# A change to a kernel

A Trainium2 kernel in raw Bass for eight cores. Each change is traced through the code before it is run; then its result is given, and at the end why.

## The inputs

From the reference program:

~~~python
D_MODEL = 1024
BATCH = 1
SEQ = 1024
DEPTH = 1
MIX_WIDTH = D_MODEL
ATTN_WIDTH = MIX_WIDTH // 2
POOL_WIDTH = MIX_WIDTH - ATTN_WIDTH
N_DIFF_HEADS = 4
DIFF_HEAD_DIM = ATTN_WIDTH // N_DIFF_HEADS // 2
DIFF_V_DIM = 2 * DIFF_HEAD_DIM
POOL_WINDOWS = (2, 4, 8, 16)
N_POOL_GROUPS = len(POOL_WINDOWS)
POOL_GROUP_DIM = POOL_WIDTH // N_POOL_GROUPS
IN_WIDTH = 3 * ATTN_WIDTH + POOL_WIDTH
FF_MULTIPLE = 256
D_FF = ((8 * D_MODEL + 3 * FF_MULTIPLE - 1) // (3 * FF_MULTIPLE)) * FF_MULTIPLE
Q_BLOCK = 128
NORM_EPS = 1e-5
kernel_name = "hymba_diffattn_multiscale_pool_block"
_drawn_inputs = setup_inputs
def setup_inputs(seed: int = 0) -> dict:
    key = jax.random.key(seed)
    ks = jax.random.split(key, 14)
    f32 = jnp.float32
    def nrm(k, shape, fan_in):
        return jax.random.normal(k, shape, f32) * (fan_in ** -0.5)
    def gain(k, shape):
        return 1.0 + 0.02 * jax.random.normal(k, shape, f32)
    return {
        "x": jax.random.normal(ks[0], (BATCH, SEQ, D_MODEL), f32),
        "norm1_g": gain(ks[1], (DEPTH, D_MODEL)),
        "w_in": nrm(ks[2], (DEPTH, D_MODEL, IN_WIDTH), D_MODEL),
        "lam_qk": 0.1 * jax.random.normal(ks[3], (DEPTH, 4, DIFF_HEAD_DIM), f32),
        "subln_g": gain(ks[4], (DEPTH, DIFF_V_DIM)),
        "pool_w": nrm(ks[5], (DEPTH, N_POOL_GROUPS, POOL_GROUP_DIM, POOL_GROUP_DIM), POOL_GROUP_DIM),
        "pool_scale": gain(ks[6], (DEPTH, POOL_WIDTH)),
        "w_out": nrm(ks[7], (DEPTH, MIX_WIDTH, D_MODEL), MIX_WIDTH),
        "norm2_g": gain(ks[8], (DEPTH, D_MODEL)),
        "w_gate": nrm(ks[9], (DEPTH, D_MODEL, D_FF), D_MODEL),
        "w_up": nrm(ks[10], (DEPTH, D_MODEL, D_FF), D_MODEL),
        "w_down": nrm(ks[11], (DEPTH, D_FF, D_MODEL), D_FF),
        "final_g": gain(ks[12], (D_MODEL,)),
    }
def setup_inputs(seed=0):
    import zlib
    import numpy as np
    out = dict(_drawn_inputs(seed))
    spreads = {}
    factors = {'lam_qk': 8.0, 'subln_g': 5.884, 'pool_scale': 5.288, 'norm2_g': 5.004, 'final_g': 2.894}
    for name, (base, spread) in spreads.items():
        noise = np.random.default_rng([zlib.crc32(name.encode()), seed]).standard_normal(out[name].shape)
        drawn = base * np.exp(spread * noise) if base else spread * noise
        out[name] = __import__('jax').numpy.asarray(drawn.astype(out[name].dtype))
    for name, factor in factors.items():
        out[name] = (out[name] * factor).astype(out[name].dtype)
    return out
~~~

## The kernel

This version passes the check below. Parts that the changes do not touch are left out, as marked.

~~~python
import math
from contextlib import ExitStack
import numpy as np
import concourse.bass as bass
from concourse import mybir
F32 = mybir.dt.float32
F32R = mybir.dt.float32r
ALU = mybir.AluOpType
ACT = mybir.ActivationFunctionType
CORES = 8
P = 128
BANK = 512
KIB = 1024
SEQ = D = 1024
HD = 64
H = G = 4
FF = 2816
NT = SEQ // P
KD = D // P
HALF = SEQ // 2
ATTN = H * P
POOL_WINDOWS = (2, 4, 8, 16)
NORM_EPS = 1e-5
LAMBDA_INIT = 0.8 - 0.6 * math.exp(-0.3 * 0)
SCALE = HD ** -0.5
MASKED = -1.0e30
LOWEST = -3.0e38
DMA_SCRATCH = 1024
RUNS = 4
RUN = P // RUNS
STRETCH = SEQ // RUNS
HALO = max(POOL_WINDOWS)
SEEN = HALO + RUN
OWN = RUNS * SEEN
OTILE = OWN // 2
SPLIT = 6
FC = 256
NCH = FF // FC
FB = FC // P
GU_SLOTS, DN_SLOTS, DN_HIGH = 5, 4, 3
def hybrid_block(nc, x_all, x_cols, x_own, x_res, w_q, w_k01, w_k23, w_v, w_u, w_out, w_gu, w_dn, g1_col, g2, gf, lam,
                 subln_col, pool_w, pscale_col, q_pos, k_pos, inv_count, out):
    with ExitStack() as ctx:
        def sem(name):
            return ctx.enter_context(nc.semaphore(name))
        def at(name, offset, shape, dt=F32):
            return nc.alloc_sbuf_tensor_at(name, [P, *shape], dt, offset=offset)
        RA = 2 * KIB
        RB = RA + 64 * KIB
        RC = RB + 64 * KIB
        RD = RC + 32 * KIB
        RE = RD + 28 * KIB
        RF = RE + 16 * KIB
# ... lines 54 to 80 left out
        sq_junk = [at("sq_junk0", RD, [D]), at("sq_junk1", RD + 4 * KIB, [D])]
        kpos = at("kpos", RD + 8 * KIB, [SEQ])
        xo_junk_v = at("xo_junk_v", RD + 12 * KIB, [D])
        xo = at("xo", RD + 16 * KIB, [2, D])
        xo_junk = at("xo_junk", RD + 24 * KIB, [D])
        attT_hi = at("attT_hi", RD, [SPLIT, H, P], F32R)
        attT_late = at("attT_late", RD + 12 * KIB, [NT - SPLIT, H, P])
        attT_lo = at("attT_lo", RD + 16 * KIB, [SPLIT, H, P], F32R)
        x2 = at("x2", RD + 24 * KIB, [D])
        k_at = [RD, RD + 4 * KIB, RC + 16 * KIB, RC + 20 * KIB]
        kT = [at(f"kT{h}", o, [SEQ]) for h, o in enumerate(k_at)]
        wq = at("wq", RE, [H, KD, P])
        wu = [at(f"wu{g}", RE + g * 4 * KIB, [KD, P]) for g in range(G)]
        wv = at("wv", RE, [KD, ATTN])
        h2n = at("h2n", RE, [D])
        h2T_hi = at("h2T_hi", RE + 4 * KIB, [KD, P], F32R)
        h2T_lo = at("h2T_lo", RE + 8 * KIB, [KD, P], F32R)
        y_out = at("y_out", RE + 12 * KIB, [D])
        mask = at("mask", RF, [SEQ])
        g2_row = at("g2_row", RF, [D])
        gf_row = at("gf_row", RF, [D])
        rs_row = at("rs_row", RF + 4 * KIB, [SEQ])
        qT = at("qT", RF + 8 * KIB, [H, P])
        mix_hi = at("mix_hi", RF + 4 * KIB, [KD, P], F32R)
        mix_lo = at("mix_lo", RF + 8 * KIB, [KD, P], F32R)
        inv_cnt = at("inv_cnt", RF + 12 * KIB, [G, P])
        ident = at("ident", RF + 14 * KIB, [P])
        small = [RF + 14 * KIB + 512]
        def tiny(name, n):
            offset, small[0] = small[0], small[0] + 32 * -(-n // 8)
            return at(name, offset, [n])
        g1c, pscale, sub_gain = tiny("g1c", KD), tiny("pscale", G), tiny("sub_gain", 2)
# ... lines 113 to 134 left out
        PS = ctx.enter_context(nc.psum_tensor("PS", [P, 8, BANK], F32))
        def bank(b):
            return PS[:, b, :]
        K_BANK = {(0, 0): 0, (0, 1): 1, (1, 0): 2, (1, 1): 3, (2, 0): 4, (2, 1): 5, (3, 0): 4, (3, 1): 5}
        XO_BANK, Q_BANK, S_BANK, T_BANK = 4, 6, 0, 6
        RS_BANK, U_BANK = (7, 5), (4, 5)
        Y_BANK, AT_BANK, A_BANK, H2_BANK, GU_BANK, FT_BANK = 7, 6, 2, 6, 2, 4
        WARM_BANK = 7
        def k_done(h, half):
            return 2 * h + half + 1
        def rooted(t):
            return 1 if t < 4 else 2 if t < 6 else 3
        WO_PARTS = (slice(4, 6), slice(0, 2), slice(2, 4), slice(6, 8))
        LAST_PARTS = (slice(0, HALF), slice(HALF, HALF + 256), slice(HALF + 256, D))
        def out_cols(cols):
            return PS[:, cols.start // BANK, cols.start % BANK:(cols.stop - 1) % BANK + 1]
        def runs(ap):
            return ap.rearrange("p (r n) -> p r n", r=RUNS)
        def u_cols(g):
            return slice(HALO - POOL_WINDOWS[g], SEEN)
# ... lines 155 to 161 left out
        wv_here, x2_here, g2_here, gf_here = sem("wv_here"), sem("x2_here"), sem("g2_here"), sem("gf_here")
        wo_here = [sem(f"wo_here{i}") for i in range(4)]
        gu_here = [[sem(f"gu_here{s}_{i}") for i in range(2)] for s in range(GU_SLOTS)]
        dn_here = [sem(f"dn_here{s}") for s in range(DN_SLOTS)]
        ident_set, mhalf_set, poolc, dvec = sem("ident_set"), sem("mhalf_set"), sem("poolc"), sem("dvec")
        sq_o, sq_o_v, pow_o, xon_ready, xo_mm, hto_a, hto_v = (
            sem("sq_o"), sem("sq_o_v"), sem("pow_o"), sem("xon_ready"), sem("xo_mm"), sem("hto_a"), sem("hto_v"))
        sq_x, pow_x, rs_mm, rs_row_ready = sem("sq_x"), sem("pow_x"), sem("rs_mm"), sem("rs_row_ready")
        xt_hi, xt_lo, hn_hi, hn_lo, hn_late = sem("xt_hi"), sem("xt_lo"), sem("hn_hi"), sem("hn_lo"), sem("hn_late")
        q_mm, qt_ready, u_mm, u_ready = sem("q_mm"), sem("qt_ready"), sem("u_mm"), sem("u_ready")
        lam_ready, lam_a, mask_ready = sem("lam_ready"), sem("lam_a"), sem("mask_ready")
        wk_hi, wk_lo, k_mm, kt_ready = sem("wk_hi"), sem("wk_lo"), sem("k_mm"), sem("kt_ready")
        s_mm, s_read, nb_ready, exp_done, att_ready = (
            sem("s_mm"), sem("s_read"), sem("nb_ready"), sem("exp_done"), sem("att_ready"))
        res_ready, y_mm, y_hi, y_lo = sem("res_ready"), sem("y_mm"), sem("y_hi"), sem("y_lo")
        t_mm, t_hi, t_lo = sem("t_mm"), sem("t_hi"), sem("t_lo")
        z_mm, z_even, z_odd, a_mm = sem("z_mm"), sem("z_even"), sem("z_odd"), sem("a_mm")
        sq_a, sq_a_v, ms_a_ready, pow_a, an_ready, at_mm, at_hi, at_lo = (
            sem("sq_a"), sem("sq_a_v"), sem("ms_a_ready"), sem("pow_a"), sem("an_ready"), sem("at_mm"), sem("at_hi"), sem("at_lo"))
        wo_hi, wo_lo, o_mm = sem("wo_hi"), sem("wo_lo"), sem("o_mm")
        x2_ready, sq_2, pow_2, h2_ready = sem("x2_ready"), sem("sq_2"), sem("pow_2"), sem("h2_ready")
# ... lines 183 to 188 left out
        y_ready = [sem(f"y_ready{i}") for i in range(2)]
        def halves(i):
            return slice(i * HALF, (i + 1) * HALF)
        def block_cols(i):
            return slice(i * P, (i + 1) * P)
        def xt_part(n):
            return (0, halves(n)) if n < 2 else (n - 1, slice(0, SEQ))
# ... lines 196 to 198 left out
            def load_xt(n):
                k, cols = xt_part(n)
                sp.dma_start(xT_raw[:, k, cols], x_cols[k, :, cols]).then_inc(xt_here[n], 16)
            def load_wk01(i):
                ks = slice(2 * i, 2 * i + 2)
                sp.dma_start(wk01_raw[:, ks, :], w_k01[:, ks, :]).then_inc(wk_here[i], 16)
            def load_wk23(h):
                sp.dma_start(wk23_raw[h - 2][:, :, :], w_k23[h - 2]).then_inc(wk_here[2 + h], 16)
            def load_x(t):
                sp.dma_start(xn[:, t, :], x_all[t * P:(t + 1) * P, :]).then_inc(x_here[t], 16)
            def load_wq(h):
                sp.dma_start(wq[:, h, :, :], w_q[:, h, :, :]).then_inc(wq_here[h], 16)
# ... lines 211 to 244 left out
            def load_gu(c):
                if c >= GU_SLOTS:
                    sp.wait_ge(gu_mm, c - GU_SLOTS + 1)
                for i in range(2):
                    ks = slice(4 * i, 4 * i + 4)
                    sp.dma_start(gu_raw[c % GU_SLOTS][:, ks, :], w_gu[c, :, ks, :]).then_inc(gu_here[c % GU_SLOTS][i], 16)
            def load_dn(c):
                if c >= DN_SLOTS:
                    sp.wait_ge(d_mm, c - DN_SLOTS + 1)
                sp.dma_start(dn_raw[c % DN_SLOTS][:, :, :], w_dn[c]).then_inc(dn_here[c % DN_SLOTS], 16)
# ... lines 255 to 278 left out
        def _(gp):
            chain = [0]
            def link(ins):
                chain[0] += 1
                ins.then_inc(poolc, 1)
                gp.wait_ge(poolc, chain[0])
# ... lines 285 to 288 left out
            gp.wait_ge(mhalf_set, 1)
            def root(ss, ms, rs, n, done, rows=slice(0, P)):
                link(nc.gpsimd.tensor_scalar(ms, ss, 1.0 / n, NORM_EPS, ALU.mult, ALU.add))
                nc.gpsimd.tensor_tensor(rs, ms, mhalf[rows, 0:ms.shape[-1]], ALU.pow).then_inc(done, 1)
            rows = slice(0, OTILE)
            gp.wait_ge(sq_o, 1)
# ... lines 295 to 301 left out
            def root_parts(parts, ready, ss, ms, rs, done):
                gp.wait_ge(ready, 1)
                link(nc.gpsimd.tensor_scalar(ms[:, 0:1], ss[:, 0:1], NORM_EPS, None, ALU.add))
                for i in range(1, parts):
                    gp.wait_ge(ready, i + 1)
                    link(nc.gpsimd.tensor_tensor(ms[:, i:i + 1], ms[:, i - 1:i], ss[:, i:i + 1], ALU.add))
                nc.gpsimd.tensor_tensor(rs[:, 0:1], ms[:, parts - 1:parts], mhalf[:, 0:1], ALU.pow).then_inc(done, 1)
# ... lines 309 to 311 left out
        def _(act):
            nc.scalar.preload_act_table_set("natural_log_exp_and_others")
            def high_wk01(i):
                ks = slice(2 * i, 2 * i + 2)
                act.wait_ge(wk_here[i], 16)
                nc.scalar.copy(wk01_high[:, ks, :], wk01_raw[:, ks, :]).then_inc(wk_hi, 1)
            def high_wk23(h):
                act.wait_ge(wk_here[2 + h], 16)
                nc.scalar.copy(wk23_high[h - 2][:, :, :], wk23_raw[h - 2][:, :, :]).then_inc(wk_hi, 1)
            def high_xt(n):
                k, cols = xt_part(n)
                act.wait_ge(xt_here[n], 16)
                nc.scalar.activation(xT_hi[:, k, cols], xT_raw[:, k, cols], ACT.Copy, scale=g1c[:, k:k + 1]).then_inc(xt_hi, 1)
            def square_x(t):
                act.wait_ge(x_here[t], 16)
                if t >= 2:
                    act.wait_ge(sq_x, t - 1)
                nc.scalar.activation(sq_junk[t % 2][:, :], xn[:, t, :], ACT.Square, accum_out=ss_x[:, t:t + 1]).then_inc(sq_x, 1)
            def high_h(t):
                act.wait_ge(pow_x, rooted(t))
                nc.scalar.activation(xn_hi[:, t, :], xn[:, t, :], ACT.Copy, scale=rs_x[:, t:t + 1]).then_inc(hn_hi, 1)
            def copy_rs(i):
                act.wait_ge(rs_mm, i + 1)
                nc.scalar.copy(rs_row[:, halves(i)], bank(RS_BANK[i])).then_inc(rs_row_ready, 1)
            def copy_q(first, last):
                act.wait_ge(q_mm, last + 1)
                nc.scalar.copy(qT[:, first:last + 1, :], bank(Q_BANK)[:, first * P:(last + 1) * P].rearrange(
                    "p (h c) -> p h c", c=P)).then_inc(qt_ready, last + 1 - first)
            def exps(h):
                for r in range(2):
                    i = 2 * h + r
                    act.wait_ge(nb_ready, i + 1)
                    nc.scalar.activation(prob[:, h % 2, r, :], prob[:, h % 2, r, :], ACT.Exp, bias=nbias[:, i:i + 1],
                                         scale=SCALE, accum_out=lsum[:, i:i + 1]).then_inc(exp_done, 1)
            def high_t(h):
                if h == 0:
                    act.wait_ge(s_mm, 2)
                for b in range(2):
                    act.wait_ge(t_mm, 2 * h + b + 1)
                    blocks = bank(T_BANK + b).rearrange("p (n c) -> p n c", c=P)
                    n = min(SPLIT - 4 * b, 4)
                    nc.scalar.copy(attT_hi[:, 4 * b:4 * b + n, h, :], blocks[:, 0:n, :]).then_inc(t_hi, 1)
                    if n < 4:
                        nc.scalar.copy(attT_late[:, :, h, :], blocks[:, n:4, :]).then_inc(t_hi, 1)
            def copy_u(g):
                act.wait_ge(u_mm, g + 1)
                b, i = divmod(g, 2)
                seen = u_cols(g)
                nc.scalar.copy(runs(uT[b][:, i, :])[:, :, seen],
                               runs(bank(U_BANK[b])[:, i * OWN:(i + 1) * OWN])[:, :, seen]).then_inc(u_ready, 1)
            def high_y():
                act.wait_ge(y_mm, 1)
                act.wait_ge(pool_here, 32)
                for g in range(G):
                    nc.scalar.activation(mix_hi[:, H + g, :], bank(Y_BANK)[:, block_cols(g)], ACT.Copy,
                                         scale=pscale[:, g:g + 1]).then_inc(y_hi, 1)
# ... lines 368 to 385 left out
                    k = 2 * b + i
                    nc.scalar.activation(hTo[:, k, :], bank(XO_BANK + b)[:, i * OWN:(i + 1) * OWN], ACT.Copy,
                                         scale=g1c[:, k:k + 1]).then_inc(hto_a, 1)
            for t in range(4, NT):
                square_x(t)
            high_h(0)
            copy_rs(0)
            copy_rs(1)
            copy_q(0, 0)
            high_h(1)
            act.wait_ge(lam_ready, 1)
            nc.scalar.activation(lam_exp[:, :], lam_sum[:, :], ACT.Exp).then_inc(lam_a, 1)
            copy_q(1, 1)
            exps(0)
            high_wk23(3)
            high_h(2)
            exps(1)
            copy_q(2, 3)
            high_h(3)
            high_t(0)
            high_h(4)
            exps(2)
            high_h(5)
            high_t(1)
            copy_u(0)
            exps(3)
            copy_u(1)
            copy_u(2)
            high_t(2)
            copy_u(3)
            high_t(3)
            def high_wo(i):
                act.wait_ge(wo_here[i], 16)
                if i == 3:
                    act.wait_ge(y_mm, 1)
                nc.scalar.copy(wo_high[:, WO_PARTS[i], :], wo_raw[:, WO_PARTS[i], :]).then_inc(wo_hi, 1)
            def high_gu(c, i):
                ks = slice(4 * i, 4 * i + 4)
                act.wait_ge(gu_here[c % GU_SLOTS][i], 16 * (c // GU_SLOTS + 1))
                if c < 2:
                    act.wait_ge(z_mm, KD)
                else:
                    act.wait_ge(gu_mm, c - 1)
                nc.scalar.copy(gu_high[c % 2][:, ks, :], gu_raw[c % GU_SLOTS][:, ks, :]).then_inc(gu_hi, 1)
            nc.scalar.preload_act_table_set("silu_and_others")
            for d in range(0, KD, 2):
# ... lines 432 to 436 left out
            def high_dn(c):
                act.wait_ge(dn_here[c % DN_SLOTS], 16 * (c // DN_SLOTS + 1))
                if c == 0:
                    act.wait_ge(z_mm, KD)
                elif c < DN_HIGH:
                    act.wait_ge(o_mm, 2)
                else:
                    act.wait_ge(d_mm, c - DN_HIGH + 1)
                nc.scalar.copy(dn_high[c % DN_HIGH][:, :, :], dn_raw[c % DN_SLOTS][:, :, :]).then_inc(dn_hi, 1)
            high_gu(0, 0)
            act.wait_ge(a_mm, 1)
# ... lines 448 to 455 left out
            def high_h2(i):
                act.wait_ge(h2_mm, i + 1)
                nc.scalar.copy(h2T_hi[:, 4 * i:4 * i + 4, :],
                               bank(H2_BANK + i).rearrange("p (n c) -> p n c", c=P)).then_inc(h2_hi, 1)
            def square_x2(i):
                act.wait_ge(x2_ready, i + 1)
                nc.scalar.activation(y_out[:, halves(i)], x2[:, halves(i)], ACT.Square, scale=D ** -0.5,
                                     accum_out=ss_2[:, i:i + 1]).then_inc(sq_2, 1)
# ... lines 464 to 470 left out
            def silu(c):
                act.wait_ge(gu_mm, c + 1)
                if c >= 2:
                    act.wait_ge(gated_ready, c - 1)
                nc.scalar.activation(silu_g[:, c % 2, :], bank(GU_BANK + c % 2)[:, 0:FC], ACT.Silu,
                                     scale=rs_2[:, 0:1]).then_inc(silu_done, 1)
            def high_act(c):
                act.wait_ge(ft_mm, c + 1)
                if c >= 2:
                    act.wait_ge(d_mm, c - 1)
                nc.scalar.copy(act_hi[:, c % 2, :], bank(FT_BANK + c % 2)[:, 0:FC]).then_inc(act_hi_ready, 1)
# ... lines 482 to 496 left out
            act.wait_ge(y_gain, len(LAST_PARTS))
            nc.scalar.activation(y_out[:, halves(1)], y_out[:, halves(1)], ACT.Copy, scale=rs_3[:, 0:1]).then_inc(y_ready[1], 1)
        @block.vector
        def _(ve):
            chain = [0]
            def link(ins):
                chain[0] += 1
                ins.then_inc(dvec, 1)
                ve.wait_ge(dvec, chain[0])
            def low_wk01(i):
                ks = slice(2 * i, 2 * i + 2)
                ve.wait_ge(wk_hi, i + 1)
                nc.vector.tensor_tensor(wk01_low[:, ks, :], wk01_raw[:, ks, :], wk01_high[:, ks, :].bitcast(F32),
                                        ALU.subtract).then_inc(wk_lo, 1)
            def low_wk23(h):
                ve.wait_ge(wk_hi, 3 + h)
                nc.vector.tensor_tensor(wk23_low[h - 2][:, :, :], wk23_raw[h - 2][:, :, :],
                                        wk23_high[h - 2][:, :, :].bitcast(F32), ALU.subtract).then_inc(wk_lo, 1)
            def low_xt(n):
                k, cols = xt_part(n)
                ve.wait_ge(xt_hi, n + 1)
                nc.vector.scalar_tensor_tensor(out=xT_lo[:, k, cols], in0=xT_raw[:, k, cols], scalar=g1c[:, k:k + 1],
                                               in1=xT_hi[:, k, cols].bitcast(F32), op0=ALU.mult,
                                               op1=ALU.subtract).then_inc(xt_lo, 1)
            def low_h(t):
                ve.wait_ge(hn_hi, t + 1)
                nc.vector.scalar_tensor_tensor(out=xn_lo[:, t, :], in0=xn[:, t, :], scalar=rs_x[:, t:t + 1],
                                               in1=xn_hi[:, t, :].bitcast(F32), op0=ALU.mult,
                                               op1=ALU.subtract).then_inc(hn_lo, 1)
            def late_h(t):
                ve.wait_ge(pow_x, rooted(t))
                nc.vector.tensor_scalar(xn[:, t, :], xn[:, t, :], rs_x[:, t:t + 1], None, ALU.mult).then_inc(hn_late, 1)
            def scaled_kt(h, half):
                ve.wait_ge(k_mm, k_done(h, 1 if h == 2 else half))
                ve.wait_ge(rs_row_ready, half + 1)
                nc.vector.tensor_tensor(kT[h][:, halves(half)], bank(K_BANK[h, half]), rs_row[:, halves(half)],
                                        ALU.mult).then_inc(kt_ready, 1)
            def pooling(g):
                w = POOL_WINDOWS[g]
                u = runs(uT[g // 2][:, g % 2, :])
                first = HALO - w + 2
                ve.wait_ge(u_ready, g + 1)
                link(nc.vector.tensor_tensor(win[0][:, :, first:SEEN], u[:, :, first:SEEN], u[:, :, first - 1:SEEN - 1], ALU.add))
                a, reach = 0, 2
                while reach < w:
                    first += reach
                    link(nc.vector.tensor_tensor(win[1 - a][:, :, first:SEEN], win[a][:, :, first:SEEN],
                                                 win[a][:, :, first - reach:SEEN - reach], ALU.add))
                    a, reach = 1 - a, 2 * reach
                mean = win[1 - a][:, :, HALO:SEEN]
                link(nc.vector.tensor_tensor(mean, win[a][:, :, HALO:SEEN], runs(inv_cnt[:, g, :]), ALU.mult))
                nc.vector.tensor_tensor(runs(resid[:, g, :]), mean, u[:, :, HALO:SEEN], ALU.subtract).then_inc(res_ready, 1)
                ve.wait_ge(res_ready, g + 1)
            def mask_max(h):
                ve.wait_ge(s_mm, h + 1)
                if h >= 2:
                    ve.wait_ge(t_mm, 2 * (h - 1))
                for r in range(2):
                    i = 2 * h + r
                    nc.vector.tensor_tensor_reduce(
                        out=prob[:, h % 2, r, :],
                        in0=PS[:, S_BANK + 2 * r:S_BANK + 2 * r + 2, :].rearrange("p b n -> p (b n)"),
                        in1=mask[:, :], scale=1.0, scalar=LOWEST, op0=ALU.add, op1=ALU.max,
                        accum_out=smax[:, i:i + 1]).then_inc(s_read, 1)
                    ve.wait_ge(s_read, i + 1)
                    nc.vector.tensor_scalar(nbias[:, i:i + 1], smax[:, i:i + 1], -SCALE, None, ALU.mult).then_inc(nb_ready, 1)
            def combine(h):
                ve.wait_ge(exp_done, 2 * h + 1)
                link(nc.vector.tensor_scalar(l1_lam[:, h:h + 1], lsum[:, 2 * h:2 * h + 1], neg_lam[:, 0:1], None, ALU.mult))
                ve.wait_ge(exp_done, 2 * h + 2)
                link(nc.vector.reciprocal(rl2[:, h:h + 1], lsum[:, 2 * h + 1:2 * h + 2]))
                link(nc.vector.tensor_tensor(cc[:, h:h + 1], rl2[:, h:h + 1], l1_lam[:, h:h + 1], ALU.mult))
                for b in range(2):
                    nc.vector.scalar_tensor_tensor(out=prob[:, h % 2, 0, halves(b)], in0=prob[:, h % 2, 1, halves(b)],
                                                   scalar=cc[:, h:h + 1], in1=prob[:, h % 2, 0, halves(b)], op0=ALU.mult,
                                                   op1=ALU.add).then_inc(att_ready, 1)
            def low_t(h):
                for b in range(2):
                    n = min(SPLIT - 4 * b, 4)
                    ve.wait_ge(t_hi, 3 * h + (3 if b else 1))
                    blocks = bank(T_BANK + b).rearrange("p (n c) -> p n c", c=P)[:, 0:n, :]
                    nc.vector.tensor_tensor(attT_lo[:, 4 * b:4 * b + n, h, :], blocks,
                                            attT_hi[:, 4 * b:4 * b + n, h, :].bitcast(F32), ALU.subtract).then_inc(t_lo, 1)
            low_wk01(0)
            low_xt(0)
# ... lines 582 to 592 left out
            for i in range(2):
                nc.vector.tensor_scalar(xo[0:OTILE, i, :], xo[0:OTILE, i, :], rs_o[0:OTILE, i:i + 1], None,
                                        ALU.mult).then_inc(xon_ready, 1)
            low_wk23(2)
            for b in range(2, 4):
                ve.wait_ge(xo_mm, b + 1)
                for i in range(2):
                    k = 2 * b + i
                    nc.vector.tensor_scalar(hTo[:, k, :], bank(XO_BANK + b)[:, i * OWN:(i + 1) * OWN], g1c[:, k:k + 1], None,
                                            ALU.mult).then_inc(hto_v, 1)
            for t in range(SPLIT, NT):
                late_h(t)
            low_h(0)
            for h in range(2):
                for half in range(2):
                    scaled_kt(h, half)
            ve.wait_ge(consts_here, 16 * 4)
            nc.vector.tensor_scalar(mask[:, :], kpos[:, :], qpos[:, 0:1], MASKED, ALU.is_gt, ALU.mult).then_inc(mask_ready, 1)
            for r in range(2):
                link(nc.vector.tensor_tensor(lam_pr[:, r, :], lam_in[:, 2 * r, :], lam_in[:, 2 * r + 1, :], ALU.mult))
                link(nc.vector.reduce_sum(lam_sum[:, r:r + 1], lam_pr[:, r, :], mybir.AxisListType.X))
            nc.vector.tensor_scalar(sub_gain[:, 0:1], sub_gain[:, 1:2], 1.0 - LAMBDA_INIT, None, ALU.mult).then_inc(lam_ready, 1)
            ve.wait_ge(lam_ready, 1)
            ve.wait_ge(mask_ready, 1)
            mask_max(0)
            ve.wait_ge(lam_a, 1)
            link(nc.vector.tensor_scalar(neg_lam[:, 1:2], lam_exp[:, 1:2], -LAMBDA_INIT, None, ALU.add))
            link(nc.vector.tensor_tensor(neg_lam[:, 0:1], neg_lam[:, 1:2], lam_exp[:, 0:1], ALU.subtract))
            low_h(1)
            combine(0)
            low_wk23(3)
            scaled_kt(2, 0)
            scaled_kt(2, 1)
            mask_max(1)
            low_h(2)
            combine(1)
            low_t(0)
            low_h(3)
            scaled_kt(3, 0)
            mask_max(2)
            low_h(4)
            combine(2)
            scaled_kt(3, 1)
            low_t(1)
            mask_max(3)
            low_h(5)
            combine(3)
            low_t(2)
            low_t(3)
            l1 = lsum[:, :].rearrange("p (h r) -> p h r", r=2)[:, :, 0]
            nc.vector.scalar_tensor_tensor(out=eps_l[:, :], in0=l1, scalar=NORM_EPS, in1=l1, op0=ALU.mult, op1=ALU.mult)
            ve.wait_ge(inv_here, 16)
            pooling(0)
            pooling(1)
            def low_wo(i):
                ve.wait_ge(wo_hi, i + 1)
                nc.vector.tensor_tensor(wo_low[:, WO_PARTS[i], :], wo_raw[:, WO_PARTS[i], :],
                                        wo_high[:, WO_PARTS[i], :].bitcast(F32), ALU.subtract).then_inc(wo_lo, 1)
            def low_gu(c, i):
                ks = slice(4 * i, 4 * i + 4)
                ve.wait_ge(gu_hi, 2 * c + i + 1)
                nc.vector.tensor_tensor(gu_low[c % GU_SLOTS][:, ks, :], gu_raw[c % GU_SLOTS][:, ks, :],
                                        gu_high[c % 2][:, ks, :].bitcast(F32), ALU.subtract).then_inc(gu_lo, 1)
            for d in range(1, KD, 2):
                ve.wait_ge(z_mm, d + 1)
                nc.vector.tensor_scalar(zT[:, d, :], bank(d % 2), g1c[:, d:d + 1], None, ALU.mult).then_inc(z_odd, 1)
                if d == 1:
                    pooling(2)
                    pooling(3)
                if d == 5:
                    ve.wait_ge(y_hi, G)
                    for g in range(G):
                        nc.vector.scalar_tensor_tensor(out=mix_lo[:, H + g, :], in0=bank(Y_BANK)[:, block_cols(g)],
                                                       scalar=pscale[:, g:g + 1], in1=mix_hi[:, H + g, :].bitcast(F32),
                                                       op0=ALU.mult, op1=ALU.subtract).then_inc(y_lo, 1)
                if d >= 3:
                    low_wo(d // 2 - 1)
# ... lines 670 to 690 left out
            def residual(i):
                ve.wait_ge(o_mm, i + 1)
                nc.vector.tensor_tensor(x2[:, halves(i)], bank(i), x2[:, halves(i)], ALU.add).then_inc(x2_ready, 1)
                ve.wait_ge(x2_ready, i + 1)
                nc.vector.tensor_tensor(h2n[:, halves(i)], x2[:, halves(i)], g2_row[:, halves(i)], ALU.mult).then_inc(h2_ready, 1)
            def low_h2(i):
                ve.wait_ge(h2_hi, i + 1)
                nc.vector.tensor_tensor(h2T_lo[:, 4 * i:4 * i + 4, :], bank(H2_BANK + i).rearrange("p (n c) -> p n c", c=P),
                                        h2T_hi[:, 4 * i:4 * i + 4, :].bitcast(F32), ALU.subtract).then_inc(h2_lo, 1)
# ... lines 700 to 707 left out
            def low_dn(c):
                ve.wait_ge(dn_hi, c + 1)
                nc.vector.tensor_tensor(dn_low[c % DN_SLOTS][:, :, :], dn_raw[c % DN_SLOTS][:, :, :],
                                        dn_high[c % DN_HIGH][:, :, :].bitcast(F32), ALU.subtract).then_inc(dn_lo, 1)
            low_dn(0)
            ve.wait_ge(pow_2, 1)
            def low_act(c):
                ve.wait_ge(act_hi_ready, c + 1)
                nc.vector.tensor_tensor(act_lo[:, c % 2, :], bank(FT_BANK + c % 2)[:, 0:FC], act_hi[:, c % 2, :].bitcast(F32),
                                        ALU.subtract).then_inc(act_lo_ready, 1)
# ... lines 718 to 733 left out
            def last_sum(i):
                ve.wait_ge(d_mm, NCH + LAST_PARTS[i].start // HALF)
                cols = LAST_PARTS[i]
                nc.vector.tensor_tensor(x2[:, cols], out_cols(cols), x2[:, cols], ALU.add).then_inc(y_sum, 1)
            def last_gain(i):
                ve.wait_ge(y_sum, i + 1)
                cols = LAST_PARTS[i]
                nc.vector.tensor_tensor(y_out[:, cols], x2[:, cols], gf_row[:, cols], ALU.mult).then_inc(y_gain, 1)
# ... lines 742 to 751 left out
        def _(pe):
            def three(dst, a_hi, a_lo, b_hi, b_lo, start, stop):
                nc.tensor.matmul(dst, a_hi, b_hi, start=start, stop=False)
                nc.tensor.matmul(dst, a_hi, b_lo, start=False, stop=False)
                return nc.tensor.matmul(dst, a_lo, b_hi, start=False, stop=stop)
            def two_halves(banks, a_hi, a_lo, b_hi, b_lo, start, stop):
                for a, b, first, last in ((a_hi, b_hi, start, False), (a_hi, b_lo, False, False), (a_lo, b_hi, False, stop)):
                    mm = [nc.tensor.matmul(bank(banks + i), a, b[:, halves(i)], start=first, stop=last) for i in range(2)]
                return mm
            def keep_warm(n, b=WARM_BANK):
                for _ in range(n):
                    nc.tensor.matmul(bank(b)[:, 0:P], ident[:, :], ident[:, :], start=True, stop=True)
            def transpose_own():
                pe.wait_ge(xon_ready, 2)
                for b in range(4):
                    for i in range(2):
                        for a in range(2):
                            c0 = i * OWN + a * OTILE
                            tr = nc.tensor.transpose(bank(XO_BANK + b)[:, c0:c0 + OTILE], xo[0:OTILE, a, block_cols(2 * b + i)],
                                                     ident[0:OTILE, 0:OTILE])
                    tr.then_inc(xo_mm, 1)
            def first_keys():
                four = [(h, half) for h in range(2) for half in range(2)]
                for half in range(2):
                    pe.wait_ge(wk_hi, 1)
                    pe.wait_ge(xt_hi, half + 1)
                    for h in range(2):
                        nc.tensor.matmul(bank(K_BANK[h, half]), wk01_high[:, 0, block_cols(h)], xT_hi[:, 0, halves(half)],
                                         start=True, stop=False)
                pe.wait_ge(wk_lo, 1)
                for h, half in four:
                    nc.tensor.matmul(bank(K_BANK[h, half]), wk01_low[:, 0, block_cols(h)], xT_hi[:, 0, halves(half)],
# ... lines 784 to 788 left out
                for k in range(1, KD):
                    if k == KD - 1:
                        transpose_own()
                    pe.wait_ge(wk_lo, k // 2 + 1)
                    pe.wait_ge(xt_lo, k + 2)
                    for h, half in four:
                        mm = three(bank(K_BANK[h, half]), wk01_high[:, k, block_cols(h)], wk01_low[:, k, block_cols(h)],
                                   xT_hi[:, k, halves(half)], xT_lo[:, k, halves(half)], False, k == KD - 1)
                        if k == KD - 1:
                            mm.then_inc(k_mm, 1)
            def keys(h, half, first=0, last=KD):
                pe.wait_ge(wk_lo, 3 + h)
                for k in range(first, last):
                    mm = three(bank(K_BANK[h, half]), wk23_high[h - 2][:, k, :], wk23_low[h - 2][:, k, :],
                               xT_hi[:, k, halves(half)], xT_lo[:, k, halves(half)], k == 0, k == KD - 1)
                if last == KD:
                    mm.then_inc(k_mm, 1)
            def queries(h):
                pe.wait_ge(wq_here[h], 16)
                for k in range(KD):
                    mm = nc.tensor.matmul(bank(Q_BANK)[:, block_cols(h)], wq[:, h, k, :], runs(hTo[:, k, :])[:, :, HALO:SEEN],
                                          start=k == 0, stop=k == KD - 1)
                mm.then_inc(q_mm, 1)
            def spread_roots(i):
                pe.wait_ge(pow_x, rooted(4 * i + 3))
                for j in range(4):
                    t = 4 * i + j
                    tr = nc.tensor.transpose(bank(RS_BANK[i])[:, block_cols(j)], rs_x[:, t:t + 1].to_broadcast([P, P]), ident[:, :])
                tr.then_inc(rs_mm, 1)
            def scores(h):
                pe.wait_ge(qt_ready, h + 1)
                if h > 0:
                    pe.wait_ge(s_read, 2 * h)
                for half in range(2):
                    pe.wait_ge(kt_ready, k_done(max(h, 1), 1))
                    for r in range(2):
                        rows = slice(r * HD, (r + 1) * HD)
                        mm = nc.tensor.matmul(bank(S_BANK + 2 * r + half), qT[rows, h, :], kT[h][rows, halves(half)],
                                              start=True, stop=True)
                mm.then_inc(s_mm, 1)
            def transpose_att(h):
                for b in range(2):
                    pe.wait_ge(att_ready, 2 * h + b + 1)
                    if h == 0:
                        pe.wait_ge(qt_ready, H)
                        pe.wait_ge(rs_row_ready, 2)
                    else:
                        pe.wait_ge(t_lo, 2 * (h - 1) + b + 1)
                    for i in range(4):
                        tr = nc.tensor.transpose(bank(T_BANK + b)[:, block_cols(i)], prob[:, h % 2, 0, block_cols(4 * b + i)],
                                                 ident[:, :])
                    tr.then_inc(t_mm, 1)
            def pool_in(g):
                b, i = divmod(g, 2)
                seen = u_cols(g)
                pe.wait_ge(wu_here[g], 16)
                if i == 1:
                    pe.wait_ge(u_ready, g)
                dst = runs(bank(U_BANK[b])[:, i * OWN:(i + 1) * OWN])[:, :, seen]
                for k in range(KD):
                    mm = nc.tensor.matmul(dst, wu[g][:, k, :], runs(hTo[:, k, :])[:, :, seen],
                                          start=k == 0, stop=k == KD - 1)
                mm.then_inc(u_mm, 1)
            def pool_out():
                pe.wait_ge(res_ready, G)
                pe.wait_ge(pool_here, 32)
                for g in range(G):
                    mm = nc.tensor.matmul(bank(Y_BANK)[:, block_cols(g)], pw[:, g, :], resid[:, g, :], start=True, stop=True)
                mm.then_inc(y_mm, 1)
            pe.wait_ge(ident_set, 1)
            keep_warm(16)
# ... lines 860 to 868 left out
            keys(2, 1, 0, 2)
            scores(0)
            pe.wait_ge(qt_ready, 1)
            queries(1)
            keys(2, 1, 2)
            scores(1)
            pe.wait_ge(qt_ready, 2)
            queries(2)
            queries(3)
            pe.wait_ge(kt_ready, k_done(2, 0))
            keys(3, 0, 0, 2)
            transpose_att(0)
            keys(3, 0, 2)
            scores(2)
            keys(3, 1)
            transpose_att(1)
            pe.wait_ge(kt_ready, k_done(3, 0))
            pool_in(0)
            scores(3)
            pool_in(1)
            pool_in(2)
            transpose_att(2)
            pool_in(3)
            transpose_att(3)
            def z_copied(d):
                pe.wait_ge(z_odd if d % 2 else z_even, d // 2 + 1)
            def att_h(d):
                dst = bank(d % 2).rearrange("p (h q) -> p h q", h=H)
                for kb in range(NT):
# ... lines 898 to 909 left out
                    else:
                        mm = nc.tensor.matmul(dst[:, :, q0:P], xn[:, kb, ds], attT_late[:, kb - SPLIT, :, q0:P],
                                              start=False, stop=kb == NT - 1)
                mm.then_inc(z_mm, 1)
            def values(d):
                z_copied(d)
                for h in range(H):
                    mm = nc.tensor.matmul(bank(A_BANK + h)[:, 0:P], zT[:, d, block_cols(h)], wv[:, d, block_cols(h)],
                                          start=d == 0, stop=d == KD - 1)
                if d == KD - 1:
                    mm.then_inc(a_mm, 1)
            pe.wait_ge(s_read, 2 * H)
            att_h(0)
            att_h(1)
            pe.wait_ge(wv_here, 16)
            pe.wait_ge(u_ready, G)
            for d in range(2, KD):
                z_copied(d - 2)
# ... lines 928 to 933 left out
            def out_project(e, i, start, stop):
                return three(bank(i), mix_hi[:, e, :], mix_lo[:, e, :], wo_high[:, e, halves(i)], wo_low[:, e, halves(i)],
                             start, stop)
            def out_pool(e):
                for i in range(2):
                    out_project(e, i, e == H, False)
# ... lines 940 to 958 left out
            def transpose_h2(i):
                pe.wait_ge(h2_ready, i + 1)
                if i == 0:
                    pe.wait_ge(at_lo, 1)
                for k in range(4):
                    tr = nc.tensor.transpose(bank(H2_BANK + i)[:, block_cols(k)], h2n[:, block_cols(4 * i + k)], ident[:, :])
                tr.then_inc(h2_mm, 1)
            def gate_up(c):
                if c >= 2:
                    pe.wait_ge(gated_ready, c - 1)
                for k in range(KD):
                    if k % 4 == 0:
                        pe.wait_ge(gu_lo, 2 * c + k // 4 + 1)
                    mm = three(bank(GU_BANK + c % 2), h2T_hi[:, k, :], h2T_lo[:, k, :], gu_high[c % 2][:, k, :],
                               gu_low[c % GU_SLOTS][:, k, :], k == 0, k == KD - 1)
                mm.then_inc(gu_mm, 1)
# ... lines 975 to 989 left out
            def transpose_act(c):
                pe.wait_ge(gated_ready, c + 1)
                if c >= 2:
                    pe.wait_ge(act_lo_ready, c - 1)
                for f in range(FB):
                    tr = nc.tensor.transpose(bank(FT_BANK + c % 2)[:, block_cols(f)], gated[:, c % 2, block_cols(f)], ident[:, :])
                tr.then_inc(ft_mm, 1)
# ... lines 997 to 1027 left out
def kernel(x, norm1_g, w_in, lam_qk, subln_g, pool_w, pool_scale, w_out, norm2_g, w_gate, w_up, w_down, final_g):
    import concourse.bacc as bacc
    from concourse.bass_utils import run_bass_kernel_spmd
    def lay(a):
        return np.ascontiguousarray(np.asarray(a, dtype=np.float32))
    def by_rows(w):
        return lay(w.reshape(KD, P, -1).transpose(1, 0, 2))
    def by_block(w):
        return lay(w.reshape(KD, P, H, P).transpose(1, 2, 0, 3))
    rows = lay(x)[0]
# ... lines 1038 to 1076 left out
    args = [nc.dram_tensor(name, list(maps[0][name].shape), F32, kind="ExternalInput").ap() for name in order]
    out = nc.dram_tensor("out_rows", [P, D], F32, kind="ExternalOutput").ap()
# ... lines 1079 to 1085 left out
~~~

## The check

Each version is built for the chip and then run in the instruction-level simulator with its race detector on. The run must end, and the outputs must be finite and agree with the reference within bounds. A version can fail by a data race, a semaphore race, a deadlock, NaN or inf, wrong values, a read of memory that it has not written, or a refusal by the build. The simulator fills memory that was never written with NaN and refuses most reads of bytes that still belong to an earlier tile. The race detector takes semaphore waits and drains, with what follows from them, as order. Queue order serves between TensorE's matmuls and transposes, except in the row-tile case below; on another engine it does not order a compute instruction's write after an earlier compute instruction's read, whatever the distance. It also counts as data races, when nothing orders them, two engines on one PSUM bank and 32-partition quadrant, reads included; two matmuls from different row tiles of one tiling mode into one bank and quadrant; and two Pool instructions in which different Q7 cores both read or both write the same 16 partitions, the cores being counted from each operand's start partition. A wait on an engine's compute instruction covers its earlier compute instructions. Most reads of SBUF or PSUM bytes last written under another tensor's name are refused, padding included.

## Change 1, to the kernel above

~~~diff
--- before.py
+++ after.py
@@ -87,8 +87,10 @@
         attT_late = at("attT_late", RD + 12 * KIB, [NT - SPLIT, H, P])
         attT_lo = at("attT_lo", RD + 16 * KIB, [SPLIT, H, P], F32R)
         x2 = at("x2", RD + 24 * KIB, [D])
-        k_at = [RD, RD + 4 * KIB, RC + 16 * KIB, RC + 20 * KIB]
+        k_at = [RD, RD + 4 * KIB, RC + 16 * KIB, RC + 24 * KIB]
         kT = [at(f"kT{h}", o, [SEQ]) for h, o in enumerate(k_at)]
+        kT_lo = [at(f"kT_lo{h}", o, [SEQ], F32R) for h, o in enumerate(k_at)]
+        kT_hi = [at(f"kT_hi{h}", o, [SEQ], F32R) for h, o in enumerate([RD + 16 * KIB, RD + 20 * KIB, RC + 20 * KIB, RC + 28 * KIB])]
         wq = at("wq", RE, [H, KD, P])
         wu = [at(f"wu{g}", RE + g * 4 * KIB, [KD, P]) for g in range(G)]
         wv = at("wv", RE, [KD, ATTN])
@@ -100,7 +102,8 @@
         g2_row = at("g2_row", RF, [D])
         gf_row = at("gf_row", RF, [D])
         rs_row = at("rs_row", RF + 4 * KIB, [SEQ])
-        qT = at("qT", RF + 8 * KIB, [H, P])
+        qT_hi = at("qT_hi", RF + 8 * KIB, [H, P], F32R)
+        qT_lo = at("qT_lo", RF + 10 * KIB, [H, P], F32R)
         mix_hi = at("mix_hi", RF + 4 * KIB, [KD, P], F32R)
         mix_lo = at("mix_lo", RF + 8 * KIB, [KD, P], F32R)
         inv_cnt = at("inv_cnt", RF + 12 * KIB, [G, P])
@@ -168,9 +171,10 @@
             sem("sq_o"), sem("sq_o_v"), sem("pow_o"), sem("xon_ready"), sem("xo_mm"), sem("hto_a"), sem("hto_v"))
         sq_x, pow_x, rs_mm, rs_row_ready = sem("sq_x"), sem("pow_x"), sem("rs_mm"), sem("rs_row_ready")
         xt_hi, xt_lo, hn_hi, hn_lo, hn_late = sem("xt_hi"), sem("xt_lo"), sem("hn_hi"), sem("hn_lo"), sem("hn_late")
-        q_mm, qt_ready, u_mm, u_ready = sem("q_mm"), sem("qt_ready"), sem("u_mm"), sem("u_ready")
+        q_mm, qt_hi, qt_ready, u_mm, u_ready = sem("q_mm"), sem("qt_hi"), sem("qt_ready"), sem("u_mm"), sem("u_ready")
         lam_ready, lam_a, mask_ready = sem("lam_ready"), sem("lam_a"), sem("mask_ready")
-        wk_hi, wk_lo, k_mm, kt_ready = sem("wk_hi"), sem("wk_lo"), sem("k_mm"), sem("kt_ready")
+        wk_hi, wk_lo, k_mm, kt_f, kt_hi, kt_ready = (
+            sem("wk_hi"), sem("wk_lo"), sem("k_mm"), sem("kt_f"), sem("kt_hi"), sem("kt_ready"))
         s_mm, s_read, nb_ready, exp_done, att_ready = (
             sem("s_mm"), sem("s_read"), sem("nb_ready"), sem("exp_done"), sem("att_ready"))
         res_ready, y_mm, y_hi, y_lo = sem("res_ready"), sem("y_mm"), sem("y_hi"), sem("y_lo")
@@ -335,8 +339,14 @@
                 nc.scalar.copy(rs_row[:, halves(i)], bank(RS_BANK[i])).then_inc(rs_row_ready, 1)
             def copy_q(first, last):
                 act.wait_ge(q_mm, last + 1)
-                nc.scalar.copy(qT[:, first:last + 1, :], bank(Q_BANK)[:, first * P:(last + 1) * P].rearrange(
-                    "p (h c) -> p h c", c=P)).then_inc(qt_ready, last + 1 - first)
+                nc.scalar.copy(qT_hi[:, first:last + 1, :], bank(Q_BANK)[:, first * P:(last + 1) * P].rearrange(
+                    "p (h c) -> p h c", c=P)).then_inc(qt_hi, last + 1 - first)
+            def high_kt(h):
+                for half in range(2):
+                    act.wait_ge(kt_f, k_done(h, half))
+                    if h == 3:
+                        act.wait_ge(k_mm, 2 * H)
+                    nc.scalar.copy(kT_hi[h][:, halves(half)], kT[h][:, halves(half)]).then_inc(kt_hi, 1)
             def exps(h):
                 for r in range(2):
                     i = 2 * h + r
@@ -392,21 +402,25 @@
             copy_rs(0)
             copy_rs(1)
             copy_q(0, 0)
+            high_kt(0)
+            high_kt(1)
             high_h(1)
             act.wait_ge(lam_ready, 1)
             nc.scalar.activation(lam_exp[:, :], lam_sum[:, :], ACT.Exp).then_inc(lam_a, 1)
             copy_q(1, 1)
             exps(0)
             high_wk23(3)
+            high_kt(2)
+            exps(1)
             high_h(2)
-            exps(1)
             copy_q(2, 3)
             high_h(3)
             high_t(0)
             high_h(4)
             exps(2)
+            high_kt(3)
+            high_t(1)
             high_h(5)
-            high_t(1)
             copy_u(0)
             exps(3)
             copy_u(1)
@@ -527,10 +541,19 @@
                 ve.wait_ge(pow_x, rooted(t))
                 nc.vector.tensor_scalar(xn[:, t, :], xn[:, t, :], rs_x[:, t:t + 1], None, ALU.mult).then_inc(hn_late, 1)
             def scaled_kt(h, half):
-                ve.wait_ge(k_mm, k_done(h, 1 if h == 2 else half))
+                ve.wait_ge(k_mm, k_done(h, 1 if h >= 2 else half))
                 ve.wait_ge(rs_row_ready, half + 1)
                 nc.vector.tensor_tensor(kT[h][:, halves(half)], bank(K_BANK[h, half]), rs_row[:, halves(half)],
-                                        ALU.mult).then_inc(kt_ready, 1)
+                                        ALU.mult).then_inc(kt_f, 1)
+            def low_kt(h):
+                for half in range(2):
+                    ve.wait_ge(kt_hi, k_done(h, half))
+                    nc.vector.tensor_tensor(kT_lo[h][:, halves(half)], kT[h][:, halves(half)],
+                                            kT_hi[h][:, halves(half)].bitcast(F32), ALU.subtract).then_inc(kt_ready, 1)
+            def low_q(first, last):
+                ve.wait_ge(qt_hi, last + 1)
+                nc.vector.tensor_tensor(qT_lo[:, first:last + 1, :], bank(Q_BANK)[:, first * P:(last + 1) * P].rearrange(
+                    "p (h c) -> p h c", c=P), qT_hi[:, first:last + 1, :].bitcast(F32), ALU.subtract).then_inc(qt_ready, last + 1 - first)
             def pooling(g):
                 w = POOL_WINDOWS[g]
                 u = runs(uT[g // 2][:, g % 2, :])
@@ -606,6 +629,9 @@
             for h in range(2):
                 for half in range(2):
                     scaled_kt(h, half)
+                if h == 0:
+                    low_q(0, 0)
+                low_kt(h)
             ve.wait_ge(consts_here, 16 * 4)
             nc.vector.tensor_scalar(mask[:, :], kpos[:, :], qpos[:, 0:1], MASKED, ALU.is_gt, ALU.mult).then_inc(mask_ready, 1)
             for r in range(2):
@@ -621,18 +647,22 @@
             low_h(1)
             combine(0)
             low_wk23(3)
+            low_q(1, 1)
             scaled_kt(2, 0)
             scaled_kt(2, 1)
+            low_kt(2)
             mask_max(1)
             low_h(2)
             combine(1)
             low_t(0)
+            low_q(2, 3)
             low_h(3)
-            scaled_kt(3, 0)
             mask_max(2)
             low_h(4)
             combine(2)
+            scaled_kt(3, 0)
             scaled_kt(3, 1)
+            low_kt(3)
             low_t(1)
             mask_max(3)
             low_h(5)
@@ -821,10 +851,12 @@
                     pe.wait_ge(s_read, 2 * h)
                 for half in range(2):
                     pe.wait_ge(kt_ready, k_done(max(h, 1), 1))
-                    for r in range(2):
-                        rows = slice(r * HD, (r + 1) * HD)
-                        mm = nc.tensor.matmul(bank(S_BANK + 2 * r + half), qT[rows, h, :], kT[h][rows, halves(half)],
-                                              start=True, stop=True)
+                    for a, b, first, last in ((qT_hi, kT_hi[h], True, False), (qT_hi, kT_lo[h], False, False),
+                                              (qT_lo, kT_hi[h], False, True)):
+                        for r in range(2):
+                            rows = slice(r * HD, (r + 1) * HD)
+                            mm = nc.tensor.matmul(bank(S_BANK + 2 * r + half), a[rows, h, :], b[rows, halves(half)],
+                                                  start=first, stop=last)
                 mm.then_inc(s_mm, 1)
             def transpose_att(h):
                 for b in range(2):
@@ -875,14 +907,14 @@
             pe.wait_ge(qt_ready, 2)
             queries(2)
             queries(3)
-            pe.wait_ge(kt_ready, k_done(2, 0))
+            pe.wait_ge(kt_f, k_done(2, 0))
             keys(3, 0, 0, 2)
             transpose_att(0)
             keys(3, 0, 2)
             scores(2)
             keys(3, 1)
             transpose_att(1)
-            pe.wait_ge(kt_ready, k_done(3, 0))
+            pe.wait_ge(kt_f, k_done(3, 0))
             pool_in(0)
             scores(3)
             pool_in(1)
~~~

### Trace

1. The hunks, in the diff's order:
- Layout: head 3's `kT` moves from `RC + 20 KIB` to `RC + 24 KIB`. `kT_lo` sits on the same bytes as `kT`. `kT_hi` goes to RD+16, RD+20, RC+20 and RC+28 KiB.
- `qT` becomes `qT_hi` (RF+8 KiB) and `qT_lo` (RF+10 KiB), 2 KiB each.
- New semaphores `qt_hi`, `kt_f`, `kt_hi`.
- ACT: `copy_q` writes `qT_hi` and counts `qt_hi`; new `high_kt`. The order gains `high_kt(0..3)`, and `exps(1)` and `high_t(1)` each move ahead of a `high_h`.
- DVE: `scaled_kt` counts `kt_f` and waits for both halves when h >= 2; new `low_kt`, `low_q`. The order gains `low_q(0,0)`, `low_q(1,1)`, `low_q(2,3)` and `low_kt(0..3)`; `scaled_kt(3,0)` moves later.
- PE: `scores` issues six matmuls per half; two waits move from `kt_ready` to `kt_f`.

2. Does writing `kT_lo` over `kT` break the naming rule? `scaled_kt` writes `kT[h]`. `high_kt` reads it under that name after `act.wait_ge(kt_f, k_done(h, half))`. `low_kt` reads `kT[h]` as in0 and writes `kT_lo[h]` at the same positions, after `ve.wait_ge(kt_hi, k_done(h, half))`, so ACT's read is finished. DVE's own read of `kT` after its own write is covered through kt_f → ACT → kt_hi. PE reads only `kT_lo` and `kT_hi`, after `kt_ready`. Clean.

3. Are `kT_hi[0]` and `kT_hi[1]` (RD+16 to RD+24) free when written? `xo` holds RD+16 to RD+24 and is last read by `transpose_own`, issued by PE before the k = 7 matmuls that increment `k_mm`. ACT's write waits for `kt_f` 1, which DVE posts after `k_mm` 1. Later `attT_lo` (RD+16 to RD+28) overwrites them in `low_t(0)`, after `t_hi`. `high_t(0)` first waits `s_mm` 2, so scores(0) and scores(1) have read them. Closed.

4. RC: `kT_hi[2]` at RC+20 is written after `kt_f` 5, hence after `k_mm` 6, one earlier than the old `kT3` there (`k_mm` 7). `kT[3]` at RC+24 and `kT_hi[3]` at RC+28 follow `k_mm` 8. The tenants of RC are left out. The old write at RC+20 came while `keys(3, 1)` could still read head 3's weights, so those operands are not at RC+20. The printed lines show no conflict.

5. `qT_lo` at RF+10 to RF+12: `mix_lo[:, H + g]` lands on the same bytes, written after `y_hi` G, hence after `y_mm` 1. Nothing printed puts `mix_lo` before scores(3). `inv_cnt` starts at RF+12, so no spill.

6. Bank 6 under `low_q`: `low_q` has one PSUM input and one SBUF input and writes SBUF, which the VectorE may do. Does DVE's read meet ACT's or PE's access? ACT's `copy_q` precedes it through `qt_hi`. PE's queries(1) waits `qt_ready` 1 and queries(2) waits `qt_ready` 2, now both posted by `low_q`. The Trainium skill's PSUM page says two engines on one bank and quadrant at once collide; here semaphores separate them. transpose_att(0) also writes bank 6, and waits for `qt_ready` H = 4. Order is safe; whether that count is reached depends on DVE's program order, which comes next.

7. Counts on `qt_ready`: `low_q(0, 0)` adds 1, `low_q(1, 1)` adds 1 (total 2), `low_q(2, 3)` adds `last + 1 - first` = 2 (total 4). `copy_q` no longer increments it. So 4 needs `low_q(2, 3)`.

8. The early trips, for a stall. DVE: scaled_kt(0,0), (0,1), `low_q(0,0)`, low_kt(0), scaled_kt(1,*), low_kt(1). ACT: copy_rs, `copy_q(0,0)`, high_kt(0) on `kt_f` 1 and 2, high_kt(1) on 3 and 4. These interlock without a cycle, given queries(0), whose call is left out. scores(0) needs `qt_ready` 1 and `kt_ready` 4: met. DVE goes mask_max(0), low_h(1), combine(0) on ACT's exps(0), low_wk23(3), `low_q(1,1)`; ACT passed `copy_q(1,1)` before exps(0), and PE issued queries(1) after scores(0). Met.

9. Next trip. PE finishes keys(2,1), `k_mm` 6; DVE does scaled_kt(2,0), (2,1), giving `kt_f` 6; ACT's high_kt(2) gives `kt_hi` 6; low_kt(2) gives `kt_ready` 6. scores(1) needs `qt_ready` 2, `s_read` 2 and `kt_ready` 4: met. mask_max(1) has `s_mm` 2, ACT's exps(1) follows, then high_h(2), which feeds low_h(2); combine(1) gets `exp_done` 4. PE issues queries(2), queries(3), giving `q_mm` 4, passes `kt_f` 5, starts keys(3,0,0,2) and reaches transpose_att(0).

10. Where does each engine stand now?
- DVE, after combine(1): `low_t(0)`, then `low_q(2, 3)`. `low_t(0)` at b = 0 waits `ve.wait_ge(t_hi, 3 * h + (3 if b else 1))`, that is `t_hi` >= 1.
- ACT, after high_h(2): `copy_q(2, 3)` runs (`q_mm` 4) and gives `qt_hi` 4; high_h(3) runs; `high_t(0)` passes `s_mm` 2 and waits `t_mm` 1.
- PE, in transpose_att(0) at b = 0: `att_ready` 1 is met by combine(0); then `pe.wait_ge(qt_ready, H)` needs 4 and the value is 2.
`qt_ready` 4 comes only from `low_q(2, 3)`, which DVE's program places behind `low_t(0)`. PE waits for DVE, DVE waits for ACT's `t_hi`, ACT waits for PE's `t_mm`. The cycle is closed.

11. Could another increment break it? `t_hi` is raised only in `high_t`, whose first call is high_t(0); `t_mm` only in `transpose_att`, in PE order after that wait. Among the printed lines nothing else raises `qt_ready`. Before the change `copy_q(2, 3)` on ACT, ahead of `high_t(0)`, supplied the 4 itself. The new dependence through DVE has no way round.

12. The rest, briefly. In scores, the two row tiles r = 0 and r = 1 write banks S_BANK + half and S_BANK + 2 + half, which differ, and each bank's group begins with `start=True`; sound. `high_kt(3)`'s wait for `k_mm` 8 is already implied by `kt_f` 7. scaled_kt(3,*) lies behind the stall and is not reached.

13. Weighing: the wait cycle in step 10 is certain on every schedule, since it rests on program order within three engines. No data race was found before it; the only open ground is the unseen RC tenants. The forecast is that the run stops with PE in transpose_att(0), ACT in high_t(0) and DVE in low_t(0), each waiting on the next.

Verdict before the run: it deadlocks (chance of passing: 3 in 100).

### Result

The version deadlocked.

~~~text
DeadlockException: Deadlock detected!
simulate(): machine quiescent with 17 timeline(s) still parked — deadlock:
  Core 0: PE waits for DVE, DVE waits for ACT, ACT waits for PE.
  Core 0: PE is stuck at I-1430 (EventSemaphore, just before kernel.py:870): qt_ready (Sem181) is 2 and must be >= 4. DVE I-841 (TensorTensor, kernel.py:555) would add 2, but comes 3 instructions after I-837, where DVE is stuck.
~~~

## Trying a fix

Step 10 found this: PE's `qt_ready` is 2 of 4 in `transpose_att(0)`, and DVE I-841, `low_q(2, 3)`, would add 2 but sits behind I-837 in `low_t(0)`. The repair must issue `low_q(2, 3)` before `low_t(0)`; weakening PE's wait would expose bank 6.

~~~diff
--- before.py
+++ after.py
@@ -655,6 +655,6 @@
             low_h(2)
             combine(1)
+            low_q(2, 3)
             low_t(0)
-            low_q(2, 3)
             low_h(3)
             mask_max(2)
~~~

`low_q(2, 3)` then needs only `qt_hi` 4, from `copy_q(2, 3)` after `q_mm` 4, which PE posts before `transpose_att(0)`. The later waits also unwind: `k_mm` 8 precedes `scaled_kt(3, 0)`, `kt_hi` 8 precedes `low_kt(3)`, and `kt_ready` 8 frees `scores(3)`. The bank 6 reads end before the transposes. The remaining risk is a left-out tenant or load in RC meeting `kT[3]` or the new `kT_hi` buffers. Chance of passing: 82 in 100.

The patched version passed the check.

The run confirms that the reordered program ends with correct values and no reported race; the patched version was not run on a chip. The patch cures the fault and adds no wait. `low_t(0)` waits in any case for transposes that PE issues only after `qt_ready` 4, so no overlap is forced away, and all of the change stays. The forecast's risk in RC was a guess at left-out tenants, and the check met no conflict there.

## Why change 1 failed

The rule is in the code: an increment placed behind a wait that depends on it never comes. Before the change `copy_q(2, 3)` raised `qt_ready` itself on ACT, ahead of `high_t(0)`, so the place of DVE's `low_t(0)` did not matter to that count. A chip would hang too (not run): the Trainium skill's page on debugging hangs lists an unsatisfiable set of semaphore waits as a cause.

The trace in hindsight. The forecast was right, and for the real cause. Step 10 decided it, on the sum of 1, 1 and 2 in step 7; both hold, and so does step 11, which finds no other way to the count.

Step 4 rested on left-out lines for the tenants of RC, and step 8 on the unprinted call of `queries(0)`. The patched version keeps the same RC layout and clears the check, so the simulator met no conflict there; that settles nothing about a chip. The trace named no second fault, and the patched run showed none.

To carry over. When a semaphore's increment moves from one engine to another, recount the value each existing wait needs, and check that the new engine reaches the increment before any wait of its own that only work behind the existing wait can meet. A wait met by work that does not lie behind the existing wait is harmless, as `low_q(2, 3)`'s wait for `qt_hi` shows.
